# A change to a kernel

A Trainium2 kernel in raw Bass. Each change is traced through the code before it is run; then its result is given, and at the end why.

## The inputs

From the reference program:

~~~python
D_MODEL = 1024
BATCH = 1
SEQ = 256
DEPTH = 2
N_A = DEPTH // 2
N_B = DEPTH - N_A
N_DENSE = (DEPTH + 1) // 2
N_MOE = DEPTH // 2
GLA_HEADS = 4
GLA_DK = D_MODEL // 2 // GLA_HEADS
GLA_DV = D_MODEL // GLA_HEADS
GLA_QK = GLA_HEADS * GLA_DK
GLA_V = GLA_HEADS * GLA_DV
GLA_GATE_RANK = 16
GLA_GATE_NORM = 16.0
GLA_CHUNK = 64
GLA_IN = 2 * GLA_QK + GLA_V + GLA_GATE_RANK + GLA_V
SB_HEADS = 8
SB_HEAD_DIM = D_MODEL // SB_HEADS
SB_BLOCK = 128
FFN_DIM = 2816
N_EXPERTS = 8
TOP_K = 2
EXPERT_DIM = 3584
RMS_EPS = 1e-6
CTX_LEN = 256
GRID_W = 64
N_EVEN = (DEPTH + 1) // 2
N_ODD = DEPTH // 2
A_GROUPS = 4
A_GROUP_DIM = 128
A_WIDTH = A_GROUPS * A_GROUP_DIM
A_CHUNK = 128
B_HEADS = 4
B_HEAD_DIM = 128
B_WIDTH = B_HEADS * B_HEAD_DIM
B_CONV = 3
GDN_CHUNK = 64
AB_SPLITS = (A_WIDTH, 2 * A_WIDTH, 2 * A_WIDTH + 3 * B_WIDTH, 2 * A_WIDTH + 4 * B_WIDTH,
             2 * A_WIDTH + 4 * B_WIDTH + 2 * B_HEADS)
AB_IN = 2 * A_WIDTH + 4 * B_WIDTH + 4 * B_HEADS
C_HEADS = 8
def setup_inputs(seed=0):
    out = dict(first_inputs(seed))
    for name, value in second_inputs(seed + 1).items():
        if name != "x":
            out[name + "_2"] = value
    return out
def setup_inputs(seed=0):
    import zlib
    import numpy as np
    out = dict(_drawn_inputs(seed))
    spreads = {}
    factors = {'ada_b_2': 2.747,
     'norm1_g_2': 4.412,
     'norm2_g_2': 3.21,
     'a_ln_g_2': 8.0,
     'a_ln_b_2': 24.552,
     'b_norm_g_2': 8.0,
     'mla_q_norm_g_2': 8.0,
     'mla_kv_norm_g_2': 8.0,
     'final_g_2': 8.034}
    for name, (base, spread) in spreads.items():
        noise = np.random.default_rng([zlib.crc32(name.encode()), seed]).standard_normal(out[name].shape)
        drawn = base * np.exp(spread * noise) if base else spread * noise
        out[name] = __import__('jax').numpy.asarray(drawn.astype(out[name].dtype))
    for name, factor in factors.items():
        out[name] = (out[name] * factor).astype(out[name].dtype)
    return out
~~~

## The kernel

This version passes the check below. Parts that the changes do not touch are left out, as marked.

~~~python
from contextlib import ExitStack
import numpy as np
import concourse.bass as bass
from concourse import mybir
F32 = mybir.dt.float32
U32 = mybir.dt.uint32
ALU = mybir.AluOpType
ACT = mybir.ActivationFunctionType
AXX = mybir.AxisListType.X
P = 128
D = 1024
KT = D // P
SEQ = 256
TT = SEQ // P
# ... lines 15 to 22 left out
F_FFN = 2816 // P
FF = 2816
EPS = 1e-6
# ... lines 26 to 34 left out
    return next(d for d in range(1, n + 1) if pattern[(s - d) % n] == pattern[s])
class Done:
    def __init__(self, sem, chain):
        self.sem, self.n, self.chain = sem, 0, chain
    def by(self, ins):
        ins.then_inc(self.sem, 1)
        self.n += 1
        self.chain[-1][self] = self.n
        return self.n
def build(nc, stream, params, where, out):
    order = []
    n_tiles = stream.shape[0]
    width = params.shape[1]
    with ExitStack() as ctx:
        def sb(name, shape, dt=F32):
            return ctx.enter_context(nc.sbuf_tensor(name, shape, dt))
        def sem(name):
            return ctx.enter_context(nc.semaphore(name))
        ring = sb("ring", [P, RING, TILE])
        par = sb("par", [P, width])
        h = sb("h", [P, TT, D])
        cx = sb("cx", [P, TT, D])
        hT = sb("hT", [P, KT, 2 * SEQ])
        ARENA = 19968
        arena = sb("arena", [P, ARENA])
        ada = sb("ada", [P, 2, 48, 2])
# ... lines 61 to 69 stand in the diff
        pe_done = Done(sem("pe_done"), chain)
        act_done = Done(sem("act_done"), chain)
        dve_done = Done(sem("dve_done"), chain)
        pool_done = Done(sem("pool_done"), chain)
        everyone = (tile_used, pe_done, act_done, dve_done, pool_done)
        def after_all(eng):
            for d in everyone:
                n = d.n if len(chain) == 1 else chain[-1].get(d, 0)
                if n and not (len(chain) > 1 and eng.engine == nc.tensor.engine and d in (tile_used, pe_done)):
                    eng.wait_ge(d.sem, n)
        def side_by_side(chains):
# ... lines 81 to 88 left out
        def link(eng, done, ins):
            eng.wait_ge(done.sem, done.by(ins))
        def c(name, a=0, b=None):
            off, n = where[name]
            return par[:, off + a:off + (n if b is None else b)]
        cur = [0]
        def reset(at=0):
            cur[0] = at
        def take(*shape):
            n = int(np.prod(shape))
# ... lines 99 to 101 left out
            if len(shape) == 2:
                v = v.rearrange("p (a b) -> p a b", a=shape[0])
            if len(shape) == 3:
                v = v.rearrange("p (a b c) -> p a b c", a=shape[0], b=shape[1])
            return v
        ident, ones = c("ident"), c("ones")
# ... lines 108 to 117 stand in the diff
        def load_turns(sp, first, end):
            with sp.Fori(first, end) as turn:
                for s in range(RING):
                    sp.wait_ge(tile_used.sem, turn * RING + (s - RING + 1))
                    sp.dma_start(ring[:, s, :], stream[turn * RING + s]).then_inc(landed[s], 16)
        def weights(pe, kind=None):
            t = tile_used.n
            if kind:
                order.append(kind)
# ... lines 127 to 129 left out
        def claim(pe, *banks):
# ... lines 131 to 134 left out
        def feature_tile(banks, src, tok0, ntok, kind=None):
# ... lines 136 to 149 left out
        def token_rows(banks, src, tok0, ktiles, cols=512, kper=4, kind=None):
            @block.tensor
            def _(pe):
                claim(pe, *banks)
                for t0 in range(0, ktiles, kper):
                    w = weights(pe, kind).rearrange("p (k n) -> p k n", k=kper)
                    for n, b in enumerate(banks):
                        for k in range(t0, min(t0 + kper, ktiles)):
                            last = nc.tensor.matmul(ps[:, b, 0:cols],
                                                    src[:, k, tok0 + n * P:tok0 + n * P + P],
                                                    w[:, k - t0, 0:cols],
                                                    start=(k == 0), stop=(k == ktiles - 1))
                    tile_used.by(last)
# ... lines 163 to 227 stand in the diff
                dve.wait_ge(tile_used.sem, tile_used.n)
                dve.wait_ge(pe_done.sem, pe_done.n) if pe_done.n else None
                dve_done.by(nc.vector.tensor_copy(dst, ps[:, b, cols]))
                freed[b] = [(dve_done, dve_done.n)]
        def settle():
            @block.tensor
            def _(pe):
                after_all(pe)
        SQUARES, SPREADS, ROOTS = 128, 136, 140
        def wait_marks(eng, marks):
            for d, n in marks:
                eng.wait_ge(d.sem, n)
# ... lines 240 to 250 left out
        def out_stage(src, ktiles, ntt, x, outs_of, diag, gate=None, hidden_ready=None, kept=None, last_rows=None,
                      gates_known=0, rows_ready=None, rows_free=()):
            down = [[6, 7, 4, 5][0:ntt], [0, 1, 2, 3] if ntt == 4 else [4, 5]]
            turned = [(6, 7), (4, 5), (6, 7), (4, 5)] if ntt == 4 else [(2, 3), (6, 7)]
            ready = [[] for _ in range(ntt)]
# ... lines 256 to 261 left out
            def products(n, t, first):
# ... lines 263 to 265 left out
                def _(pe):
                    wait_marks(pe, marks)
                    claim(pe, b)
                    for k in range(ktiles):
                        at = first + k // kper
                        if t == 0 and k % kper == 0:
                            pe.wait_ge(landed[at % RING], 16 * (at // RING + 1))
# ... lines 273 to 298 left out
            def add(n, t, summed, rows_known):
                b, xs = down[n][t], x(t)[:, n * 512:n * 512 + 512]
# ... lines 301 to 312 left out
                def _(act):
                    act.wait_ge(dve_done.sem, dve_done.n)
                    at = SQUARES + 2 * t + n
# ... lines 316 to 330 left out
                def _(pool):
                    pool.wait_ge(dve_done.sem, dve_done.n)
                    inverse_root(pool, small[:, r:r + 1], small[:, v:v + 1])
            def scale(t):
                r = small[:, ROOTS + t:ROOTS + t + 1]
                @block.vector
                def _(dve):
                    dve.wait_ge(pool_done.sem, pool_done.n)
                    o, i_ = (diag[:, t, :], ident) if kept is None else (kept[:, t, :], x(t))
                    dve_done.by(nc.vector.tensor_scalar(o, i_, r, float(D) ** 0.5, ALU.mult, ALU.mult))
                return dve_done.n
            def turn_tile(t, scaled):
                marks = []
                for b, q in zip(turned[t], range(2)):
                    @block.tensor
                    def _(pe):
                        claim(pe, b)
                        pe.wait_ge(dve_done.sem, scaled)
                        for j in range(4):
                            cols = slice((4 * q + j) * P, (4 * q + j + 1) * P)
# ... lines 351 to 358 left out
            def fill(t, marks):
                for b, q in zip(turned[t], range(2)):
                    @(block.vector, block.scalar)[q]
                    def _(eng):
                        eng.wait_ge(pe_done.sem, marks[q])
                        for dst, gain, shift in outs_of(t):
                            for j in range(4):
                                k = 4 * q + j
                                o, i_ = dst[:, k, t * P:t * P + P], ps[:, b, j * P:j * P + P]
                                g, sh = gain[:, k:k + 1], None if shift is None else shift[:, k:k + 1]
                                if q == 0:
                                    ins = nc.vector.tensor_scalar(o, i_, g, sh, ALU.mult,
                                                                  *(() if shift is None else (ALU.add,)))
                                elif shift is None:
                                    ins = nc.scalar.activation(o, i_, ACT.Copy, scale=g)
                                else:
                                    ins = nc.scalar.activation(o, i_, ACT.Identity, bias=sh, scale=g)
                        done = (dve_done, act_done)[q]
                        freed[b] = [(done, done.by(ins))]
                        ready[t].append((done, done.n))
            def write(t):
                r = small[:, ROOTS + t:ROOTS + t + 1]
                for half in range(2):
                    cols = slice(half * 512, half * 512 + 512)
                    @block.vector
                    def _(dve):
                        dve.wait_ge(pool_done.sem, pool_done.n)
# ... lines 386 to 390 left out
            for n in range(2):
                first = tile_used.n
                for t in range(ntt):
# ... lines 394 to 407 left out
                    scaled[t] = scale(t)
            def finish():
                fill(ntt - 1, turn_tile(ntt - 1, scaled[ntt - 1]))
            return finish, ready
        written = []
# ... lines 413 to 438 stand in the diff
        def ada_lane():
            groups = ADA_FIRST
            def spread(pe, n):
                for q in range(2):
# ... lines 443 to 463 left out
                def _(dve):
                    after_all(dve)
                    dve_done.by(nc.vector.tensor_copy(arow[:, n % 2, :], ps[:, 7, 0:256]))
                yield
            @block.tensor
            def _(pe):
                after_all(pe)
                spread(pe, groups - 1)
            @block.vector
            def _(dve):
                after_all(dve)
                dve_done.by(nc.vector.tensor_tensor(ada_flat[:, 0:16 * groups], ps[:, 6, 0:16 * groups],
                                                    c("ada_b", 0, 16 * groups), ALU.add))
# ... lines 477 to 479 left out
            def _(dve):
                after_all(dve)
                link(dve, dve_done, nc.vector.tensor_scalar(small[:, a:b_], small[:, a:b_], 1.0 / n, EPS,
                                                            ALU.mult, ALU.add))
            @block.gpsimd
            def _(pool):
                after_all(pool)
                inverse_root(pool, small[:, a + 16:b_ + 16], small[:, a:b_])
        def transpose_rows(src, ntt, evac):
            for t in range(ntt):
                for q in range(2):
                    b = 4 + q
                    @block.tensor
                    def _(pe):
                        after_all(pe) if t == q == 0 else None
                        claim(pe, b)
                        for j in range(4):
                            last = nc.tensor.transpose(ps[:, b, j * P:j * P + P],
                                                       src[:, t, (4 * q + j) * P:(4 * q + j + 1) * P], ident)
                        pe_done.by(last)
                    @block.vector
                    def _(dve):
                        dve.wait_ge(pe_done.sem, pe_done.n)
                        for j in range(4):
                            last = evac(ps[:, b, j * P:j * P + P], 4 * q + j, t)
# ... lines 505 to 510 stand in the diff
                    return
                yield
        def gla_parts():
            reset()
# ... lines 515 to 517 left out
            v = take(TT, D)
# ... lines 519 to 527 left out
            xs = arena[:, 0:TT * D].rearrange("p (a b) -> p a b", a=TT)
            return qdec, kinv, kend, q31, q30, q20, expb, expnb, expe, v, rT, la, tmp, glr, bend, de, e12, aT, oo, xs
        qdec, kinv, kend, q31, q30, q20, expb, expnb, expe, v, rT, la, tmp, glr, bend, de, e12, aT, oo, xs = gla_parts()
        pb = ps[:, 0:2, :].rearrange("p b (h n c) -> p (b h) n c", h=2, c=CHUNK)
        def gate_steps():
            @block.gpsimd
            def _(pool):
                pool_done.by(nc.gpsimd.memset(aT, 0.0))
# ... lines 536 to 545 left out
            def _(dve):
                after_all(dve)
                dve_done.by(nc.vector.tensor_copy(glr[0:16, :], ps[0:16, 0, 0:SEQ]))
# ... lines 549 to 553 left out
                    nc.tensor.matmul(ps[:, 1 + t, :], glr[0:16, t * P:t * P + P], c("gate_up")[0:16, :],
                                     start=True, stop=False)
                    last = nc.tensor.matmul(ps[:, 1 + t, :], ones[0:1, :], c("gate_b")[0:1, :],
                                            start=False, stop=True)
# ... lines 558 to 567 left out
            def _(dve):
                after_all(dve)
                dve_done.by(nc.vector.scalar_tensor_tensor(la, ps[:, 1:3, :], 0.0, tmp, ALU.min, ALU.subtract))
# ... lines 571 to 581 left out
            def _(act):
                after_all(act)
                link(act, act_done, nc.scalar.activation(expb.rearrange("p h t -> p (h t)"), ps[:, 0:2, :], ACT.Exp))
                link(act, act_done, nc.scalar.activation(expnb.rearrange("p h t -> p (h t)"), ps[:, 0:2, :], ACT.Exp,
                                                         scale=-1.0))
            yield
            @block.vector
            def _(dve):
                after_all(dve)
                link(dve, dve_done, nc.vector.tensor_copy(bend, pb[:, :, :, CHUNK - 1]))
                for hh in range(H1):
                    ins = nc.vector.tensor_tensor(
                        expe[:, hh, :].rearrange("p (n c) -> p n c", c=CHUNK),
                        bend[:, hh, :].unsqueeze(2).to_broadcast([P, 4, CHUNK]), pb[:, hh, :, :], ALU.subtract)
                dve_done.by(ins)
            yield
            @block.scalar
            def _(act):
                after_all(act)
# ... lines 601 to 616 stand in the diff
                after_all(pe)
            for n in range(2):
                feature_tile([2 + n, 2 + n], hT, 0, SEQ, "gla")
                @block.vector
                def _(dve):
# ... lines 622 to 627 left out
            for n in range(2):
                feature_tile([4 + n, 4 + n], hT, 0, SEQ, "gla")
# ... lines 630 to 661 left out
            for hh in range(H1):
                b = 2 + hh
                @block.tensor
                def _(pe):
                    pe.wait_ge(dve_done.sem, keys_ready)
                    pe.wait_ge(pool_done.sem, pool_done.n)
# ... lines 668 to 678 left out
                def _(dve):
                    dve.wait_ge(pe_done.sem, pe_done.n)
                    dve.wait_ge(pool_done.sem, pool_done.n)
# ... lines 682 to 721 left out
                dve_done.by(last)
            yT = hT
            yield from transpose_rows(oo, TT, lambda part, k, t: nc.vector.scalar_tensor_tensor(
                yT[:, k, t * P:t * P + P], part, c("gla_head")[:, k % 2:k % 2 + 1], rT[:, k, t * P:t * P + P],
# ... lines 726 to 733 stand in the diff
        @block.gpsimd
        def _(pool):
            after_all(pool)
            pool_done.by(nc.gpsimd.tensor_copy(later_cond, cond))
        cond_kept = pool_done.n
        rows_copied = {}
        def ada_products(n):
            @block.tensor
            def _(pe):
                claim(pe, 3)
                pe.wait_ge(pool_done.sem, cond_kept)
# ... lines 745 to 755 left out
            def _(dve):
                dve.wait_ge(tile_used.sem, tile_used.n)
                rows_copied[n] = dve_done.by(nc.vector.tensor_copy(later_rows[:, n % 2, :], ps[:, 3, 0:256]))
# ... lines 759 to 772 left out
        for eng in (block.tensor, block.scalar, block.vector, block.gpsimd):
            @eng
            def _(e):
                e.wait_ge(rest_in, 16 * (1 + TT))
# ... lines 777 to 779 left out
        def feed_forward(nf, hid, sg, finish, ready):
# ... lines 781 to 799 left out
            def _(pe):
                begin(pe, 0)
                wait_marks(pe, ready[0])
                up(pe, 0, [slice(0, P)])
            finish()
            @block.tensor
            def _(pe):
                wait_marks(pe, ready[1])
# ... lines 808 to 812 left out
            def _(act):
                for f in range(nf):
# ... lines 815 to 817 left out
                    nc.scalar.activation(sg[:, f % RING, :], ps[:, BANKS_PLAIN[f % RING], 0:SEQ],
                                         ACT.Silu).then_inc(ffn_silu, 1)
# ... lines 820 to 834 left out
        def _(dve):
            dve_done.by(nc.vector.memset(small[:, 480:496], 0.0))
        mod = small[:, 64:64 + 64].rearrange("p (a k) -> p a k", k=KT)
        def modulation(layer, which, gain, streams=2):
            out_ = []
            @block.vector
            def _(dve):
                after_all(dve)
                for s in range(2):
                    shift = ada[:, layer, 24 * which:24 * which + 8, s]
                    scale = ada[:, layer, 24 * which + 8:24 * which + 16, s]
                    dst = mod[:, s, :]
# ... lines 847 to 868 left out
        def _(pool):
            pool.wait_ge(dve_done.sem, dve_done.n)
            inverse_root(pool, small[:, 166:168], small[:, 164:166])
        @block.vector
        def _(dve):
            dve.wait_ge(pool_done.sem, pool_done.n)
# ... lines 875 to 882 left out
        finish, ready = out_stage(hT, KT, TT, lambda t: h[:, t, :], lambda t: [(hT, c("ffn0"), None)], diag)
        feed_forward(F_FFN, hid, sg, finish, ready)
        hT2 = take(KT, SEQ)
        mark = cur[0]
        finish, ready = out_stage(hid, F_FFN, TT, lambda t: h[:, t, :],
# ... lines 888 to 904 left out
        def _(act):
            nc.scalar.preload_act_table_set("natural_log_exp_and_others")
        def first_key_tile():
            w = ring[:, tile_used.n % RING, :].rearrange("p (k n) -> p k n", k=KT)
            def part(pe, t):
                wait_marks(pe, ready[t])
# ... lines 911 to 917 left out
            def _(pe):
                weights(pe)
                claim(pe, 0)
                part(pe, 0)
            finish()
            @block.tensor
            def _(pe):
                tile_used.by(part(pe, 1))
# ... lines 926 to 928 left out
            def _(dve):
                dve.wait_ge(tile_used.sem, tile_used.n)
                keys_known[n] = dve_done.by(nc.vector.tensor_copy(of_pair(kT, n), ps[:, 0, :]))
                freed[0] = [(dve_done, dve_done.n)]
# ... lines 933 to 1035 left out
        def _(pe):
            pe.wait_ge(dve_done.sem, dve_done.n)
        xT = hT[:, :, SEQ:2 * SEQ]
        finish, ready = out_stage(oT, KT, TT, lambda t: h[:, t, :], lambda t: [(xT, c("ffn1"), None)], None, kept=xn)
# ... lines 1040 to 1098 left out
        def _(dve):
            dve_done.by(nc.vector.tensor_tensor(wsel[:, :, 0], top[:, :, 1], top[:, :, 0], ALU.subtract))
        @block.scalar
        def _(act):
            act.wait_ge(dve_done.sem, dve_done.n)
            act_done.by(nc.scalar.activation(wsel[:, :, 1], wsel[:, :, 0], ACT.Exp))
# ... lines 1105 to 1111 left out
        def _(dve):
            dve.wait_ge(pe_done.sem, ranks_summed)
            link(dve, dve_done, nc.vector.tensor_copy(rank_count.rearrange("p t n -> p (t n)"), ps[:, 4, 0:24]))
            dve_done.by(pick_of(dve, 0))
        first_picked = dve_done.n
        @block.vector
        def _(dve):
            link(dve, dve_done, nc.vector.tensor_reduce(over[:, 0:1], rank_count[:, TT, :], AXX, ALU.max))
            dve_done.by(nc.vector.tensor_scalar(flag, over[:, 0:1], float(CAP), None, ALU.is_gt))
# ... lines 1121 to 1158 left out
        def hid_made(eng, m):
            if m >= 0:
                eng.wait_ge(moe_hid[m % RING], m // RING + 1)
# ... lines 1162 to 1222 left out
        def ctx_columns(t, q):
            (_, _), (gain, shift) = first_mod
            for j in range(4):
                k = 4 * q + j
                o, i_ = hT[:, k, t * P:t * P + P], ps[:, 6 + q, j * P:j * P + P]
# ... lines 1228 to 1234 left out
        def read_flag(eng, name):
            eng.wait_ge(dve_done.sem, flag_known)
            flagged[name] = eng.value_load(flag[0:1, 0:1], min_val=0, max_val=1)
        @block.tensor
        def _(pe):
# ... lines 1240 to 1242 left out
            for e in range(EXPERTS):
                at = e * per
                pe.wait_ge(moe_tokens, e + 1)
                for s in range(nf if e == 0 else 0):
                    pe.wait_ge(landed[slot(at + s)], wait_of(at + s))
                    hid_made(pe, s - (2 if 2 <= s % RING < 6 else RING if s % RING == 6 else 3))
                    if up_bank[s % RING] == 6 and s >= RING:
                        pe.wait_ge(moe_rows_out, 2 * sum(at_ < s for at_ in ROWS_AT))
                        pe.wait_ge(moe_ctx_out, 2 * sum(at_ < s for at_ in CTX_AT))
# ... lines 1252 to 1312 left out
        def _(act):
            wait_marks(act, routed)
            for e in range(EXPERTS):
                for s in range(nf):
                    act.wait_ge(tile_used.sem, moe_t0 + e * per + s + 1)
                    hid_made(act, e * nf + s - 2)
                    nc.scalar.activation(sg[:, s % 2, :], ps[:, up_bank[s % RING], 0:CAP], ACT.Silu).then_inc(moe_silu, 1)
                    if e == 0 and s - 1 in ROWS_AT:
                        n = ROWS_AT.index(s - 1)
                        act.wait_ge(moe_rows, n + 2)
                        nc.scalar.activation(place[:, 4 * n + 2:4 * n + 4, :].rearrange("p e t -> p (e t)"), ps[:, 7, :],
                                             ACT.Copy).then_inc(moe_rows_out, 1)
# ... lines 1325 to 1388 left out
        oring = take(2, TILE)
        ohid = take(nf, SEQ)
        osg = take(2, SEQ)
        ogate = take(TT, 1)
# ... lines 1393 to 1399 stand in the diff
                    if main_end[d]:
                        sp.wait_ge(d.sem, main_end[d])
                with sp.Fori(0, EXPERTS * per // 2) as i:
                    for s in range(2):
                        sp.wait_ge(over_used, i * 2 + (s + 1))
                        sp.dma_start(oring[:, s, :], stream[i * 2 + (moe_t0 + s)]).then_inc(over_landed[s], 16)
# ... lines 1406 to 1443 left out
        def _(act):
            with act.If(flagged["act"] > 0):
                after_all(act)
                with act.Fori(0, EXPERTS) as e:
                    with act.Fori(0, nf // 2) as g:
                        for s in range(2):
                            act.wait_ge(over_used, e * per + g * 2 + (s + 3))
                            act.wait_ge(over_hid, e * nf + g * 2 + (s + 1))
                            nc.scalar.activation(osg[:, s, :], ps[:, 4 + s, 0:SEQ], ACT.Silu).then_inc(over_silu, 1)
# ... lines 1453 to 1484 left out
        def two_norms(t):
            gain_row = c("final1")
            taken = {}
            for first in (True, False):
                @block.scalar
                def _(act):
                    q = 1 if first else 0
                    act.wait_ge(pe_done.sem, last_spread[t]) if first else act.wait_ge(dve_done.sem, taken[0])
# ... lines 1493 to 1495 left out
                def _(dve):
                    q = 0 if first else 1
                    dve.wait_ge(pe_done.sem, last_spread[t]) if first else dve.wait_ge(act_done.sem, act_done.n - 1)
# ... lines 1499 to 1508 left out
        def scale_twice(t):
# ... lines 1510 to 1520 left out
            def _(pool):
                pool.wait_ge(dve_done.sem, dve_done.n)
                inverse_root(pool, r, v)
            @block.vector
            def _(dve):
                dve.wait_ge(pool_done.sem, pool_done.n)
                dve_done.by(nc.vector.tensor_scalar(lat_diag[:, t, :], ident, r[:, 0:1], float(D) ** 0.5,
                                                    ALU.mult, ALU.mult))
            return dve_done.n
        def lat_columns(t, scaled):
            (gain, shift), _ = first_mod
            marks = []
            for q in range(2):
# ... lines 1534 to 1543 left out
                def _(eng):
                    eng.wait_ge(pe_done.sem, pe_done.n)
                    for j in range(4):
                        k = 4 * q + j
                        o, i_ = hT[:, k, SEQ + t * P:SEQ + t * P + P], ps[:, b, j * P:j * P + P]
                        if q == 0:
                            ins = nc.vector.tensor_scalar(o, i_, gain[:, k:k + 1], shift[:, k:k + 1], ALU.mult, ALU.add)
                        else:
                            ins = nc.scalar.activation(o, i_, ACT.Identity, bias=shift[:, k:k + 1], scale=gain[:, k:k + 1])
                    done = (dve_done, act_done)[q]
# ... lines 1554 to 1574 left out
        columns = lat_columns(0, scaled[0])
# ... lines 1576 to 1578 left out
        def _(pe):
            wait_marks(pe, columns)
# ... lines 1581 to 1640 left out
        def tile_products(kind, banks):
            halves = []
            w = None
            for half in range(2):
# ... lines 1645 to 1647 left out
                for k in range(KT):
                    @block.tensor
                    def _(pe):
# ... lines 1651 to 1656 left out
                        if k == KT - 1:
                            done = (pe_done, tile_used)[half]
# ... lines 1659 to 1662 left out
        def evacuated(halves, banks, dsts, func, after=()):
            for mark, b, dst in zip(halves, banks, dsts):
                @block.scalar
                def _(act):
                    wait_marks(act, [mark, *after])
                    act_done.by(nc.scalar.activation(dst, ps[:, b, :], func))
                    freed[b] = [(act_done, act_done.n)]
# ... lines 1670 to 1724 left out
            def _(act):
                after_all(act)
                for i in range(2):
                    act_done.by(nc.scalar.activation(cb[:, i, :], ps[:, bank[i], :], ACT.Copy, scale=tap(1, i)))
# ... lines 1729 to 1741 left out
            def _(act):
                after_all(act)
                for i in range(2):
                    act_done.by(nc.scalar.activation(full[i], cb[:, i, :], ACT.Silu))
# ... lines 1746 to 1748 left out
                def _(act):
                    after_all(act)
                    for i in range(2):
                        act_done.by(nc.scalar.activation(cb[:, i, :], full[i], ACT.Square))
# ... lines 1753 to 1765 left out
                def _(dve):
                    after_all(dve)
                    dve_done.by(nc.vector.tensor_scalar(st, ps[:, bank[0], 0:2 * T4], EPS, None, ALU.add))
                @block.gpsimd
                def _(pool):
                    after_all(pool)
                    inverse_root(pool, st, st)
# ... lines 1773 to 1836 left out
            def _(dve):
                after_all(dve)
                link(dve, dve_done, nc.vector.tensor_copy(abv.rearrange("p t n -> p (t n)"), ps[:, 2, 0:64]))
                dve_done.by(nc.vector.tensor_tensor(lal, abv[:, :, 0:8], bc8(c("dt_bias")), ALU.add))
# ... lines 1841 to 1885 left out
            def _(dve):
                after_all(dve)
                dve_done.by(nc.vector.scalar_tensor_tensor(bgs, egs, -1.0, beta, ALU.mult, ALU.mult))
# ... lines 1889 to 1923 left out
            def _(dve):
                for t in range(T4):
                    last = nc.vector.tensor_tensor(vn[:, t, :], vn[:, t, :], c("ln_b"), ALU.add)
                dve_done.by(last)
# ... lines 1928 to 2022 left out
                def _(act):
                    after_all(act)
                    act_done.by(nc.scalar.activation(at, at, ACT.Exp))
# ... lines 2026 to 2033 left out
                def _(pool):
                    after_all(pool)
                    link(pool, pool_done, nc.gpsimd.tensor_tensor(compact(UM), compact(Atc), x.level(0), ALU.mult))
                    pool_done.by(nc.gpsimd.tensor_tensor(compact(UM), small_both(ident_c), compact(UM), ALU.subtract))
# ... lines 2038 to 2045 left out
                def _(dve):
                    dve.wait_ge(pe_done.sem, pe_done.n)
                    dve_done.by(nc.vector.tensor_tensor(at, at, ps[:, b, :], ALU.mult))
# ... lines 2049 to 2058 left out
                def _(pool):
                    after_all(pool)
                    pool_done.by(nc.gpsimd.tensor_tensor(heads(at), heads(at), both(x.tri), ALU.mult))
                yield
                @block.scalar
                def _(act):
                    after_all(act)
                    act_done.by(nc.scalar.activation(TM, ps[:, b, 0:CW], ACT.Copy))
# ... lines 2067 to 2072 left out
            def _(pool):
                after_all(pool)
                pool_done.by(nc.gpsimd.memset(x.full, 0.0))
            def masked(step, lev):
                @block.vector
                def _(dve):
                    after_all(dve)
                    dve_done.by(nc.vector.tensor_tensor(compact(X), compact(x.pairs[step % 2][:, 0:CW]), x.level(lev), ALU.mult))
# ... lines 2081 to 2101 left out
                    def _(act):
                        after_all(act)
                        act_done.by(nc.scalar.activation(XT, ps[:, x.b_level, 0:CW], ACT.Copy))
# ... lines 2105 to 2166 left out
                def _(pool):
                    after_all(pool)
                    nc.gpsimd.tensor_tensor(heads(r_), heads(vt[:, T, :]), vecs(be), ALU.mult)
                    pool_done.by(nc.gpsimd.tensor_tensor(heads(x.kdec), heads(kt[:, T, :]), vecs(ed), ALU.mult))
# ... lines 2171 to 2228 left out
                def _(act):
                    after_all(act)
                    act_done.by(nc.scalar.activation(side, ps[x.dst, b, 0:CW], ACT.Copy))
# ... lines 2232 to 2256 left out
                def _(act):
                    after_all(act)
                    act_done.by(nc.scalar.activation(r_, ps[:, b, :], ACT.Copy))
# ... lines 2260 to 2290 left out
                    def _(act):
                        after_all(act)
                        act_done.by(nc.scalar.activation(osum[:, T, :], ps[:, b, :], ACT.Copy))
                else:
                    @block.vector
                    def _(dve):
                        after_all(dve)
                        dve_done.by(nc.vector.tensor_tensor(osum[:, T, :], osum[:, T, :], ps[:, b, :], ALU.add))
# ... lines 2299 to 2351 left out
            def _(dve):
                after_all(dve)
                dve_done.by(nc.vector.tensor_scalar(v, sq, 1.0 / P, EPS, ALU.mult, ALU.add))
            @block.gpsimd
            def _(pool):
                after_all(pool)
                inverse_root(pool, root, v)
# ... lines 2359 to 2375 left out
        finish, ready = out_stage(yT, KT, 4, both_rows, lambda t: [(hT, *shifted[t])], diag,
                                  gate=(0, 0, (0, 1), gate_rows, gate_scr), gates_known=0,
                                  rows_ready=last_rows_of, rows_free=lanes_end)
# ... lines 2379 to 2468 left out
        finish, ready = out_stage(hid, F_FFN, 4, both_rows, lambda t: [(hT, *shifted[t])], diag,
                                  gate=(0, 1, (0, 1), *gate), hidden_ready=hidden_ready)
# ... lines 2471 to 2482 left out
        MLA_LANES = 4
        lane_pp = [take(512) for _ in range(MLA_LANES)]
        lane_pT = [take(T4, SEQ) for _ in range(MLA_LANES)]
        turned = [zq[:, n // 2, n % 2 * P:n % 2 * P + P] for n in range(MLA_LANES)]
# ... lines 2487 to 2517 left out
            def _(pe):
                for t in range(3):
                    part(pe, t, 0, first)
# ... lines 2521 to 2528 left out
            def _(dve):
                after_all(dve)
                for t in range(T4):
                    dve_done.by(nc.vector.tensor_copy(zkv[:, t, :], ps[:, t, 0:320]))
# ... lines 2533 to 2562 left out
            def _(dve):
                after_all(dve)
                nc.vector.tensor_scalar(ckvT[:, 0, :], ps[:, 0, :], c("kv_n")[:, 0:1], None, ALU.mult)
                dve_done.by(nc.vector.tensor_copy(krT, ps[:, 2, :]))
            @block.scalar
            def _(act):
                after_all(act)
                act_done.by(nc.scalar.activation(ckvT[:, 1, :], ps[:, 1, :], ACT.Copy, scale=c("kv_n")[:, 1:2]))
# ... lines 2571 to 2573 left out
        def head_rows(what, banks, stops):
            free = {b: others(marks_here()) for b in banks}
            for i in range(8):
# ... lines 2577 to 2593 left out
                    def _(dve):
                        wait_marks(dve, [known])
                        free[b] = [(dve_done, dve_done.by(nc.vector.tensor_copy(dst, ps[:, b, :])))]
                else:
                    @block.scalar
                    def _(act):
                        wait_marks(act, [known])
                        free[b] = [(act_done, act_done.by(nc.scalar.activation(dst, ps[:, b, :], ACT.Copy)))]
# ... lines 2602 to 2608 left out
            def _(pe):
                after_all(pe)
# ... lines 2611 to 2614 left out
            def _(dve):
                after_all(dve)
                for t in range(TT):
                    dve_done.by(nc.vector.tensor_copy(zq[:, t, :], ps[:, 4 + t, 0:384]))
# ... lines 2619 to 2651 left out
            def _(pe):
                after_all(pe)
# ... lines 2654 to 2689 left out
            def _(dve):
                after_all(dve)
                dve_done.by(nc.vector.tensor_copy(qrT.rearrange("p k t -> p (k t)"), ps[:, 4:6, :]))
            yield
        side_by_side([key_lane(), query_lane()])
        scale = float(128 + 64) ** -0.5
# ... lines 2696 to 2757 left out
                def _(dve):
                    after_all(dve)
                    dve_done.by(nc.vector.tensor_copy(oT[:, hh, :], ps[:, b0, 0:SEQ]))
                yield
        side_by_side([latent_lane(n) for n in range(MLA_LANES)])
# ... lines 2763 to 2768 left out
        (sc_l, sh_l), _ = modulation(1, 1, c("norm2_1"))
        finish, ready = out_stage(oT, KT, TT, lambda t: h[:, t, :], lambda t: [(hT, sc_l, sh_l)], diag,
# ... lines 2771 to 2780 left out
        def _(sp):
            load_turns(sp, moe_turn, n_tiles // RING)
            for t in range(n_tiles // RING * RING, n_tiles):
                sp.wait_ge(tile_used.sem, t - RING + 1)
                sp.dma_start(ring[:, t % RING, :], stream[t]).then_inc(landed[t % RING], 16)
            for t, cols, known in written:
                sp.wait_ge(dve_done.sem, known)
                sp.dma_start(out["out"][t * P:t * P + P, cols], h[:, t, cols]).then_inc(stored, 16)
            sp.wait_ge(stored, 16 * len(written))
# ... lines 2790 to 2796 left out
    def rows(w, col, cols=512, kper=4):
# ... lines 2798 to 2875 left out
def parameters(i):
# ... lines 2877 to 2904 left out
    out["w_glr"] = ktiles(i["gla_w_in"][0][:, 2048:2064])
# ... lines 2906 to 2929 left out
        before = (j < k) if d == 0 else (j > k)
# ... lines 2931 to 2937 left out
    rows_, grid = SEQ // 64, 64
    row = np.repeat(np.arange(rows_, dtype=f32), grid)
    colv = np.tile(np.arange(grid, dtype=f32), rows_)
    inv = (f32(10000.0) ** (-np.arange(16, dtype=f32) / f32(16))).astype(f32)
# ... lines 2942 to 2950 stand in the diff
    return np.concatenate(list(out.values()), axis=1).astype(f32), where
def kernel(**inputs):
    import concourse.bacc as _bacc
    from concourse.bass_utils import run_bass_kernel_spmd as _run
    i = {k: np.asarray(v) for k, v in inputs.items()}
    par, where = parameters(i)
    arrays = {
        "in_params": np.ascontiguousarray(par),
# ... lines 2959 to 2961 left out
    shapes = {"in_stream": (TILES, P, TILE)} | {n: a.shape for n, a in arrays.items()}
    nc = _bacc.Bacc("TRN2", target_bir_lowering=False, num_devices=1)
    aps = {n: nc.dram_tensor(n, a, F32, kind="ExternalInput").ap() for n, a in shapes.items()}
    out = nc.dram_tensor("out_0", (SEQ, D), F32, kind="ExternalOutput").ap()
# ... lines 2966 to 2970 left out
~~~

## The check

Each version is built for the chip and then run in the instruction-level simulator with its race detector on. The run must end, and the outputs must be finite and agree with the reference within bounds. A version can fail by a data race, a semaphore race, a deadlock, NaN or inf, wrong values, a read of memory that it has not written, or a refusal by the build. The simulator fills memory that was never written with NaN and refuses most reads of bytes that still belong to an earlier tile.

## Change 1, to the kernel above

~~~diff
--- before.py
+++ after.py
@@ -61,9 +61,10 @@
         small = sb("small", [P, 512])
         ps = ctx.enter_context(nc.psum_tensor("ps", [P, 8, 512], F32))
         landed = [sem(f"landed{i}") for i in range(RING)]
+        ident_in = sem("ident_in")
         params_in = sem("params_in")
         rest_in = sem("rest_in")
-        x_in = sem("x_in")
+        x_in = [sem(f"x_in{t}") for t in range(TT)]
         stored = sem("stored")
         chain = [{}]
         tile_used = Done(sem("tile_used"), chain)
@@ -108,10 +109,14 @@
         block = ctx.enter_context(nc.Block())
         @block.sync
         def _(sp):
-            first = where["first"]
-            sp.dma_start(par[:, 0:first], params[:, 0:first]).then_inc(params_in, 16)
+            now, first = where["now"], where["first"]
+            for t in range(TT):
+                sp.dma_start(h[:, t, :], out["x"][t * P:t * P + P, :]).then_inc(x_in[t], 16)
+            sp.dma_start(par[:, now:first], params[:, now:first]).then_inc(params_in, 16)
             for t in range(RING):
                 sp.dma_start(ring[:, t, :], stream[t]).then_inc(landed[t], 16)
+        def load_rest(sp):
+            first = where["first"]
             sp.dma_start(par[:, first:width], params[:, first:width]).then_inc(rest_in, 16)
             for t in range(TT):
                 sp.dma_start(cx[:, t, :], out["ctx"][t * P:t * P + P, :]).then_inc(rest_in, 16)
@@ -163,65 +168,73 @@
             return tile_used.n
         def inverse_root(pool, out_, in_):
             link(pool, pool_done, nc.gpsimd.tensor_tensor(out_, in_, half_pow[:, 0:in_.shape[1]], ALU.pow))
-        def norm_T_steps(x, outs, tok0, scratch, bank0=0, at=0, keep=False):
-            for t in range(TT):
+        def first_norm(gain, scratch, at=0):
+            known = []
+            def total(t):
+                @block.vector
+                def _(dve):
+                    dve.wait_ge(act_done.sem, act_done.n)
+                    dve_done.by(nc.vector.tensor_scalar(small[:, at + 2 + t:at + 3 + t], small[:, at + t:at + t + 1], 1.0 / D,
+                                                        EPS, ALU.mult, ALU.add))
+                @block.gpsimd
+                def _(pool):
+                    pool.wait_ge(dve_done.sem, dve_done.n)
+                    inverse_root(pool, small[:, at + 4 + t:at + 5 + t], small[:, at + 2 + t:at + 3 + t])
+            def square(t):
                 @block.scalar
                 def _(act):
-                    after_all(act)
-                    link(act, act_done, nc.scalar.activation(scratch[:, t, :], x[:, t, :], ACT.Square,
+                    act.wait_ge(x_in[t], 16)
+                    link(act, act_done, nc.scalar.activation(scratch[:, t, :], h[:, t, :], ACT.Square,
                                                              accum_out=small[:, at + t:at + t + 1]))
-            yield
-            @block.vector
-            def _(dve):
-                dve.wait_ge(act_done.sem, act_done.n)
-                link(dve, dve_done, nc.vector.tensor_scalar(small[:, at + 2:at + 4], small[:, at:at + 2], 1.0 / D, EPS,
-                                                            ALU.mult, ALU.add))
-            @block.gpsimd
-            def _(pool):
-                pool.wait_ge(dve_done.sem, dve_done.n)
-                inverse_root(pool, small[:, at + 4:at + 6], small[:, at + 2:at + 4])
-            yield
-            for t in range(TT):
+            def turned(t):
                 @block.vector
                 def _(dve):
+                    if t == 0:
+                        dve.wait_ge(ident_in, 16)
                     dve.wait_ge(pool_done.sem, pool_done.n)
-                    o, i_ = (scratch[:, t, :], x[:, t, :]) if keep else (scratch[:, t, 0:P], ident)
-                    link(dve, dve_done, nc.vector.tensor_scalar(o, i_, small[:, at + 4 + t:at + 5 + t], None,
-                                                                ALU.mult))
+                    link(dve, dve_done, nc.vector.tensor_scalar(scratch[:, t, 0:P], ident, small[:, at + 4 + t:at + 5 + t],
+                                                                None, ALU.mult))
                 for q in range(2):
-                    b = bank0 + (2 * t + q) % 3
                     @block.tensor
                     def _(pe):
-                        claim(pe, b)
+                        if q == 0:
+                            pe.wait_ge(x_in[t], 16)
                         pe.wait_ge(dve_done.sem, dve_done.n)
                         for j in range(4):
                             cols = slice((4 * q + j) * P, (4 * q + j + 1) * P)
-                            o = ps[:, b, j * P:j * P + P]
-                            if keep:
-                                last = nc.tensor.transpose(o, scratch[:, t, cols], ident)
-                            else:
-                                last = nc.tensor.matmul(o, x[:, t, cols], scratch[:, t, 0:P], start=True, stop=True)
+                            last = nc.tensor.matmul(ps[:, 2 * t + q, j * P:j * P + P], h[:, t, cols], scratch[:, t, 0:P],
+                                                    start=True, stop=True)
                         pe_done.by(last)
+                return pe_done.n
+            def columns(t, mark):
+                ready = []
                 for q in range(2):
-                    b = bank0 + (2 * t + q) % 3
+                    b = 2 * t + q
                     @(block.vector, block.scalar)[q]
                     def _(eng):
-                        eng.wait_ge(pe_done.sem, pe_done.n - 1 + q)
-                        for dst, gain, shift in outs:
-                            for j in range(4):
-                                k = 4 * q + j
-                                o, i_ = dst[:, k, tok0 + t * P:tok0 + t * P + P], ps[:, b, j * P:j * P + P]
-                                g, sh = gain[:, k:k + 1], None if shift is None else shift[:, k:k + 1]
-                                if q == 0:
-                                    ins = nc.vector.tensor_scalar(o, i_, g, sh, ALU.mult,
-                                                                  *(() if shift is None else (ALU.add,)))
-                                elif shift is None:
-                                    ins = nc.scalar.activation(o, i_, ACT.Copy, scale=g)
-                                else:
-                                    ins = nc.scalar.activation(o, i_, ACT.Identity, bias=sh, scale=g)
+                        if q == 1 and t == 0:
+                            eng.wait_ge(ident_in, 16)
+                        eng.wait_ge(pe_done.sem, mark - 1 + q)
+                        for j in range(4):
+                            k = 4 * q + j
+                            o, i_, g = hT[:, k, t * P:t * P + P], ps[:, b, j * P:j * P + P], gain[:, k:k + 1]
+                            if q == 0:
+                                ins = nc.vector.tensor_scalar(o, i_, g, None, ALU.mult)
+                            else:
+                                ins = nc.scalar.activation(o, i_, ACT.Copy, scale=g)
                         done = (dve_done, act_done)[q]
                         freed[b] = [(done, done.by(ins))]
-                yield
+                        ready.append((done, done.n))
+                return ready
+            square(0)
+            total(0)
+            square(1)
+            first = turned(0)
+            total(1)
+            known.append(columns(0, first))
+            second = turned(1)
+            known.append(columns(1, second))
+            return known
         def copy_bank(b, dst, cols=slice(0, 512)):
             @block.vector
             def _(dve):
@@ -413,26 +426,23 @@
         half_pow = small[:, 496:512]
         @block.scalar
         def _(act):
-            for t in range(TT):
-                act.dma_start(h[:, t, :], out["x"][t * P:t * P + P, :]).then_inc(x_in, 16)
+            now = where["now"]
+            act.dma_start(par[:, 0:now], params[:, 0:now]).then_inc(ident_in, 16)
         @block.gpsimd
         def _(pool):
             pool_done.by(nc.gpsimd.memset(half_pow, -0.5))
-        for eng in (block.tensor, block.scalar, block.vector, block.gpsimd):
-            @eng
-            def _(e):
-                e.wait_ge(params_in, 16)
-                e.wait_ge(x_in, 16 * TT)
         ADA_ROOM = 2 * 256 + KT * 32
         cond = arena[:, ARENA - ADA_ROOM:ARENA - 2 * 256].rearrange("p (k m) -> p k m", k=KT)
-        @block.vector
-        def _(dve):
-            dve_done.by(nc.vector.memset(cond, 0.0))
-        @block.scalar
-        def _(act):
-            act.wait_ge(dve_done.sem, dve_done.n)
-            link(act, act_done, nc.scalar.activation(cond[:, :, 0:2], c("cond").rearrange("p (k n) -> p k n", k=KT),
-                                                     ACT.Silu))
+        def silu_of_cond():
+            @block.vector
+            def _(dve):
+                dve_done.by(nc.vector.memset(cond, 0.0))
+            @block.scalar
+            def _(act):
+                act.wait_ge(params_in, 16)
+                act.wait_ge(dve_done.sem, dve_done.n)
+                link(act, act_done, nc.scalar.activation(cond[:, :, 0:2], c("cond").rearrange("p (k n) -> p k n", k=KT),
+                                                         ACT.Silu))
         arow = arena[:, ARENA - 2 * 256:].rearrange("p (a n) -> p a n", a=2)
         picks = ident.rearrange("p (j m) -> p j m", j=LANES)[:, :, 0:2]
         ada_flat = ada.rearrange("p l n c -> p (l n c)")
@@ -505,6 +515,11 @@
                         dve_done.by(last)
                         freed[b] = [(dve_done, dve_done.n)]
                     yield
+        def at_rounds(lane, rounds):
+            for n in range(max(rounds) + 1):
+                if n in rounds:
+                    next(lane)
+                yield
         def some(lane, turns_, every):
             for n in range(turns_ * every):
                 if n % every == 0 and next(lane, "end") == "end":
@@ -601,16 +616,29 @@
                 link(act, act_done, nc.scalar.activation(expe, expe, ACT.Exp))
                 link(act, act_done, nc.scalar.activation(de, bend, ACT.Exp))
             yield
-        def value_steps():
-            @block.tensor
-            def _(pe):
-                after_all(pe)
+        def value_steps(ready):
             for n in range(2):
-                token_rows([4, 5], hT, 0, KT, kind="gla_v")
-                for t in range(TT):
-                    copy_bank(4 + t, v[:, t, n * 512:n * 512 + 512])
-                yield
-                yield
+                for half in range(2):
+                    @block.tensor
+                    def _(pe):
+                        if half == 0:
+                            claim(pe, 4, 5)
+                        w = weights(pe, "gla_v").rearrange("p (k n) -> p k n", k=4)
+                        for t in range(TT):
+                            if n == half == 0:
+                                wait_marks(pe, ready[t])
+                            for k in range(4 * half, 4 * half + 4):
+                                last = nc.tensor.matmul(ps[:, 4 + t, :], hT[:, k, t * P:t * P + P], w[:, k - 4 * half, :],
+                                                        start=(k == 0), stop=(k == KT - 1))
+                        tile_used.by(last)
+                    if half == 1:
+                        for t in range(TT):
+                            copy_bank(4 + t, v[:, t, n * 512:n * 512 + 512])
+                    if n < 1 or half < 1:
+                        yield
+                        yield
+                        if half == 1 or n == 1:
+                            yield
         def gla_steps():
             @block.tensor
             def _(pe):
@@ -726,8 +754,13 @@
                 ALU.mult, ALU.mult))
             yield
         ada_turns = ada_lane()
-        side_by_side([norm_T_steps(h, [(hT, c("attn0"), None)], 0, xs), some(ada_turns, 1, 2)])
-        side_by_side([gate_steps(), value_steps(), some(ada_turns, 1, 2)])
+        ready = first_norm(c("attn0"), xs)
+        silu_of_cond()
+        for eng in (block.tensor, block.scalar, block.vector, block.gpsimd):
+            @eng
+            def _(e):
+                e.wait_ge(params_in, 16)
+        side_by_side([gate_steps(), value_steps(ready), at_rounds(ada_turns, (2, 8))])
         side_by_side([gla_steps(), some(ada_turns, 48 // LANES, 2)])
         later_cond = c("w_glr", 0, KT * 32).rearrange("p (k m) -> p k m", k=KT)
         later_rows = c("w_glr", KT * 32, KT * 32 + 512).rearrange("p (a n) -> p a n", a=2)
@@ -1393,7 +1426,9 @@
         moe_turn = -(-tile_used.n // RING)
         @block.sync
         def _(sp):
-            load_turns(sp, 1, moe_turn)
+            load_turns(sp, 1, 2)
+            load_rest(sp)
+            load_turns(sp, 2, moe_turn)
             read_flag(sp, "sp")
             with sp.If(flagged["sp"] > 0):
                 for d in everyone:
@@ -2942,9 +2977,9 @@
     ang = np.concatenate([row[:, None] * inv, colv[:, None] * inv], axis=-1)
     out["cos"] = np.cos(ang).astype(f32).reshape(TT, P, 32).transpose(1, 0, 2).reshape(P, -1)
     out["sin"] = np.sin(ang).astype(f32).reshape(TT, P, 32).transpose(1, 0, 2).reshape(P, -1)
-    early = ["ident", "ones", "cond", "attn0", "ada_b", "w_glr", "gate_up", "gate_b", "gla_sum", "gla_mask", "gla_head"]
+    early = ["ident", "attn0", "ones", "cond", "ada_b", "w_glr", "gate_up", "gate_b", "gla_sum", "gla_mask", "gla_head"]
     out = {name: out[name] for name in early} | out
-    where, at = {"first": sum(out[name].shape[1] for name in early)}, 0
+    where, at = {"first": sum(out[name].shape[1] for name in early), "now": sum(out[name].shape[1] for name in early[:2])}, 0
     for name, a in out.items():
         where[name] = (at, a.shape[1])
         at += a.shape[1]
~~~

### Trace

1. Hunks, in order.
 - Semaphores: `ident_in` is added, and `x_in` becomes a list of TT=2.
 - Sync queue head: it loads h[t] (x_in[t]), then par[now:first] (params_in), then the ring. `load_rest` (par[first:], cx, rest_in) becomes a function called later.
 - `norm_T_steps` becomes `first_norm`: scratch xs, small columns 0..5, PSUM banks 0..3, hT columns 0..255, and no `after_all`.
 - Scalar queue: it loads par[0:now] (ident_in) instead of h. The wait of four engines on params_in and x_in is removed here, and the cond work becomes `silu_of_cond`.
 - `at_rounds` is added. `value_steps` is rewritten on banks 4 and 5.
 - Call site: `first_norm`, then `silu_of_cond`, then the params_in wait on four engines, then the lanes.
 - Sync: turn 1, `load_rest`, then turns 2 onward.
 - Host: `early` is reordered and `where["now"]` added.

2. Host layout. `early[:2]` is ident and attn0, so par[0:now] holds exactly those, and par[now:first] holds ones, cond, ada_b and the rest of the early set. The two DMAs write disjoint columns. `c(name)` looks offsets up by name, so the reorder moves every reader consistently.

3. Counts in `first_norm`, following code order.
 - act_done: square(0)=1, square(1)=2, columns(0)=3, columns(1)=4.
 - dve_done: total(0)=1, turned(0)=2, total(1)=3, columns(0)=4, turned(1)=5, columns(1)=6.
 - pe_done: turned(0)=1,2 and turned(1)=3,4.
 - pool_done: half_pow memset=1, roots=2 and 3.

4. Can a mark be too small? total(0) waits act_done≥1 and reads column 0. The pool waits dve_done≥1. turned(0) waits pool_done≥2, which needs both the memset and the first root. PE waits x_in[0] and dve_done≥2. columns(0, 2) waits pe_done≥1 on Vector (bank 0) and ≥2 on Scalar (bank 1). For t=1, total(1) waits act_done≥2, turned(1) waits pool_done≥3, PE waits dve_done≥5, and columns(1, 4) waits 3 and 4. Every mark covers its producer.

5. Does a bank collide? PE writes banks 0 and 1 for t=0, then 2 and 3 for t=1, while Vector and Scalar read 0 and 1. Bank 1 is read only after pe_done 2, and no bank is rewritten within the norm, so the missing `claim` costs nothing here.

6. Scratch: square(1) writes scratch[:,1,:], and turned(1) overwrites its first 128 columns. turned(1) waits pool_done≥3, behind dve_done 3, behind act_done 2. The write is ordered.

7. ident and attn0 readers. Vector waits ident_in at t=0 of `turned`, before both ident and gain. Scalar waits ident_in at t=0, q=1 of `columns`. PE reads scratch and h only. The cond read has `act.wait_ge(params_in, 16)`, and the others wait params_in before the lanes.

8. h readers: Scalar waits x_in[t] in `square`, and PE waits x_in[t] at q=0. Vector reads h later, behind pe_done marks that lie after PE's wait.

9. The removed `after_all(act)` at the head of the old squares needs its waits listed. `everyone` includes pool_done. At that point pool_done.n was 1, from `pool_done.by(nc.gpsimd.memset(half_pow, -0.5))`. So the old square waited for the memset, Vector waited for the square, and the pool waited for Vector before the root. The memset was ordered before the root through Scalar and Vector.

10. Is the memset still ordered before its first read? The new square waits only `act.wait_ge(x_in[t], 16)`. `total(0)` on Vector waits only act_done. The pool waits `pool.wait_ge(dve_done.sem, dve_done.n)`, i.e. 1, and `inverse_root` then reads `half_pow[:, 0:in_.shape[1]]`. No increment in that chain follows pool_done 1. The `link` in `inverse_root` waits after its own issue, to value 2. No other pool block is traced between the memset and `total(0)`: the lines around the memset and the call are defs or printed. So the read of small[:,496:497] has only queue order behind the write on the same engine.

11. Does queue order suffice? The Trainium skill's GPSIMD page says completion does not hold back the next Pool instruction; each core starts its share of N+1 once its share of N is finished. It reports stale bytes where another core's partitions are read. Here memset and root use the same partitions, so the page does not show silicon reading stale data. It does not promise that a write has landed before the next instruction reads either; completion is tied to the drained write, which nothing awaits here. The kernel treats such pairs as needing a wait: `link(pool, pool_done, nc.gpsimd.tensor_tensor(compact(UM), ...))` sits before the dependent UM instruction on the pool. A detector that asks for semaphore order would report the half_pow pair. In time the memset is microseconds ahead, so one judging by actual overlap would not.

12. `value_steps`. Half 0 claims 4 and 5, runs k 0..3 with start at k=0 on bank 4 then bank 5; half 1 runs k 4..7 and stops. At n=half=0, `wait_marks(pe, ready[t])` covers both columns writers. Copies follow half 1 and wait tile_used; at n=1 the claim waits for those copies. Bank-wide clearing touches nothing else in 4 or 5. The tile order within "gla_v" is unchanged: n, then k half.

13. `at_rounds(ada_turns, (2, 8))` advances the lane twice, as the two earlier `some(ada_turns, 1, 2)` calls did. The ada lane uses banks 6 and 7. cond is written by `silu_of_cond` before the lanes begin. How `side_by_side` seeds its chains is left out.

14. Can `load_rest` deadlock? Turn 1 needs tile_used up to RING. Before the rest_in wait PE uses 4 value tiles, 8 feature tiles and the ada tiles; turn 1 is issued before the rest, and `load_rest` itself waits for nothing, so it cannot hold back the later turns that bring the others. The wait for 16 * (1 + TT) = 48 is met by three DMAs. Turns 2 to moe_turn continue the slot sequence.

15. Weighing. Counts, banks, scratch, loads and tile order hold. The one lost edge is memset of half_pow to the first root on the pool, present on every schedule. Its consequence depends on whether same-engine pool order satisfies the race detector; the kernel's habit of linking such pairs suggests not. The forecast is a data race on half_pow, with a pass as the close alternative.

Verdict before the run: it fails with a data race (chance of passing: 45 in 100).

### Result

The version failed with a data race.

~~~text
RaceCondition: Single-core race (core 0)
READ(small) without proper synchronization with prior op WRITE(small) which is Pool instruction #5, but this READ is only synchronized with Pool instructions through #4.
Prior Instruction I-67 :  PL Memset out=[dt.float32@small_set+496:[[512, 128], [1, 16]]] mode=Const constant=3204448256  update:S[pool_done]++1
Current Instruction I-80 :  PL TensorTensor wait:S[dve_done]>=1 out=[dt.float32@small_set+4:[[512, 128], [1, 1]]] in=[dt.float32@small_set+2:[[512, 128], [1, 1]], dt.float32@small_set+496:[[512, 128], [1, 1]]] op=AluOpType.pow  update:S[pool_done]++1
Prior Instruction Traceback:
  File 
~~~

## Trying a fix

Step 10 found this fault: the memset of `half_pow` is I-67, Pool instruction #5, writing `small_set+496`; the first `inverse_root` is I-80, reading it behind `S[dve_done]>=1` only, synchronized through #4. The printed traceback is cut after "File". A repair must make the Pool queue await the memset's own increment; linking at the producer covers every root.

~~~diff
--- before.py
+++ after.py
@@ -431,5 +431,5 @@
         @block.gpsimd
         def _(pool):
-            pool_done.by(nc.gpsimd.memset(half_pow, -0.5))
+            link(pool, pool_done, nc.gpsimd.memset(half_pow, -0.5))
         ADA_ROOM = 2 * 256 + KT * 32
         cond = arena[:, ARENA - ADA_ROOM:ARENA - 2 * 256].rearrange("p (k m) -> p k m", k=KT)
~~~

`link` keeps `pool_done` at 1 for the memset and adds a Pool wait for that value before the first root, so later marks are unchanged. The memset depends on nothing, so no deadlock follows. The other first-norm marks hold in the trace. What remains is a second fault hidden behind this early stop, for instance in the lanes or the delayed `load_rest`, whose neighbouring lines are partly left out. Chance of passing: 84 in 100.

The patched version passed the check.

The patched version passed the simulator's check; it was not run on a chip. The patch cures the fault: the Pool queue waits for the memset's own increment before it issues the first `pow`, and every mark keeps its value. All hunks of the change stay. It gives up only the overlap of the memset with later Pool instructions. The try's "must" is too strict: a wait for `pool_done` at 1 on Scalar before the first square would also order the memset before the root, through Scalar and Vector. No run tested the other hunks alone.

## Why change 1 failed

The deciding rule comes from the message: queue order on Pool does not order a read after a write, so a wait or an explicit drain has to.

In the kernel before the change, `after_all(act)` before the squares likely carried pool_done through Scalar and Vector. The seeding in `side_by_side` is left out.

On a chip (not run) harm is unclear. Both operands start at the same partition, so the core that writes the bytes of a partition also reads them. The Trainium skill's GPSIMD page describes stale reads for different cores.

The trace in hindsight. The forecast was right, by the right cause: steps 9 and 10 found the lost pool_done edge. The counts in steps 3 and 4 hold when recounted.

Step 11 left open whether the detector accepts Pool queue order; the result settles that it does not. Its "microseconds ahead" was a guess. Step 9's value of 1 under `side_by_side` rests on left-out seeding, and step 14's tile counts rest partly on left-out lines. The patched version passed, so no second fault appears in the simulator in the counts, banks, loads or ring order.

To carry over. When a change replaces a broad wait such as `after_all` with hand-picked ones, list each semaphore it carried and find which later reads depended on it through other engines, including a constant written and read on the same Pool queue.
